# A change to a kernel

A Trainium2 kernel in raw Bass. Each change is traced through the code before it is run; then its result is given, and at the end why.

## The inputs

From the reference program:

~~~python
D_MODEL = 1024
BATCH = 1
SEQ = 256
DEPTH = 1
N_ATTN_HEADS = 8
HEAD_DIM = 64
D_ATTN = N_ATTN_HEADS * HEAD_DIM
ROT_DIM = HEAD_DIM // 4
ROPE_THETA = 500000.0
MOBA_BLOCK = 256
MOBA_TOPK = 3
MOBA_Q_CHUNK = 32
N_SSM_HEADS = 16
SSM_HEAD_DIM = 64
D_SSM = N_SSM_HEADS * SSM_HEAD_DIM
SSM_GROUPS = 2
SSM_HEADS_PER_GROUP = N_SSM_HEADS // SSM_GROUPS
D_STATE = 128
CONV_K = 4
SSD_CHUNK = 256
D_CONV = D_SSM + 2 * SSM_GROUPS * D_STATE
DT_MIN = 0.001
DT_MAX = 0.1
D_MIX = D_ATTN + D_SSM
D_IN_PROJ = 3 * D_ATTN + D_SSM + D_CONV + N_SSM_HEADS
SPLIT_POINTS = (D_ATTN, 2 * D_ATTN, 3 * D_ATTN, 3 * D_ATTN + D_SSM, 3 * D_ATTN + D_SSM + D_CONV)
D_FF = 2816
FFN_RESIDUAL_WEIGHT = 0.5
EPS = 1e-6
kernel_name = "hymba_moba_ssd_macaron_layer"
_drawn_inputs = setup_inputs
def setup_inputs(seed: int = 0) -> dict:
    key = jax.random.key(seed)
    ks = jax.random.split(key, 20)
    f32 = jnp.float32
    def normal(k, shape, scale):
        return jax.random.normal(k, shape, f32) * scale
    def gain(k, shape):
        return 1.0 + 0.02 * jax.random.normal(k, shape, f32)
    dt_init = jnp.exp(jax.random.uniform(ks[9], (DEPTH, N_SSM_HEADS), f32,
                                         math.log(DT_MIN), math.log(DT_MAX)))
    return {
        "x": normal(ks[0], (BATCH, SEQ, D_MODEL), 1.0),
        "ffn1_norm": gain(ks[1], (DEPTH, D_MODEL)),
        "ffn1_w1": normal(ks[2], (DEPTH, D_MODEL, D_FF), D_MODEL ** -0.5),
        "ffn1_w3": normal(ks[3], (DEPTH, D_MODEL, D_FF), D_MODEL ** -0.5),
        "ffn1_w2": normal(ks[4], (DEPTH, D_FF, D_MODEL), D_FF ** -0.5),
        "mix_norm": gain(ks[5], (DEPTH, D_MODEL)),
        "w_in": normal(ks[6], (DEPTH, D_MODEL, D_IN_PROJ), D_MODEL ** -0.5),
        "conv_w": normal(ks[7], (DEPTH, CONV_K, D_CONV), CONV_K ** -0.5),
        "conv_b": normal(ks[8], (DEPTH, D_CONV), 0.01),
        "dt_bias": dt_init + jnp.log(-jnp.expm1(-dt_init)),
        "A_log": jnp.log(jax.random.uniform(ks[10], (DEPTH, N_SSM_HEADS), f32, 1.0, 16.0)),
        "D_skip": 1.0 + 0.1 * jax.random.normal(ks[11], (DEPTH, N_SSM_HEADS), f32),
        "attn_out_norm": gain(ks[12], (DEPTH, D_ATTN)),
        "ssd_out_norm": gain(ks[13], (DEPTH, D_SSM)),
        "w_out": normal(ks[14], (DEPTH, D_MIX, D_MODEL), D_MIX ** -0.5),
        "ffn2_norm": gain(ks[15], (DEPTH, D_MODEL)),
        "ffn2_w1": normal(ks[16], (DEPTH, D_MODEL, D_FF), D_MODEL ** -0.5),
        "ffn2_w3": normal(ks[17], (DEPTH, D_MODEL, D_FF), D_MODEL ** -0.5),
        "ffn2_w2": normal(ks[18], (DEPTH, D_FF, D_MODEL), D_FF ** -0.5),
        "final_norm": gain(ks[19], (D_MODEL,)),
    }
def setup_inputs(seed=0):
    import zlib
    import numpy as np
    out = dict(_drawn_inputs(seed))
    spreads = {}
    factors = {'ffn1_norm': 4.797,
     'conv_b': 7.336,
     'attn_out_norm': 6.924,
     'ssd_out_norm': 4.88,
     'ffn2_norm': 8.0,
     'final_norm': 2.846}
    for name, (base, spread) in spreads.items():
        noise = np.random.default_rng([zlib.crc32(name.encode()), seed]).standard_normal(out[name].shape)
        drawn = base * np.exp(spread * noise) if base else spread * noise
        out[name] = jnp.asarray(drawn.astype(out[name].dtype))
    for name, factor in factors.items():
        out[name] = (out[name] * factor).astype(out[name].dtype)
    return out
~~~

## The kernel

This version passes the check below. Parts that the changes do not touch are left out, as marked.

~~~python
from contextlib import ExitStack
import numpy as np
import concourse.bass as bass
from concourse import mybir
P = 128
SEQ, D, F = 256, 1024, 2816
TT = SEQ // P
KD = D // P
HEADS, HD, ROT = 8, 64, 16
D_ATTN = HEADS * HD
SH, SP_, GROUPS = 16, 64, 2
D_SSM = SH * SP_
# ... lines 13 to 15 left out
D_MIX = D_ATTN + D_SSM
# ... lines 17 to 28 left out
M_CHUNK = {"z0": 0, "q": 16, "k": 20, "z1": 24, "v": 28}
M_CONV, M_OUT = 4, 32
CHUNK_COL = {"q": 0, "k": D_ATTN, "v": 2 * D_ATTN, "z0": 3 * D_ATTN, "z1": 3 * D_ATTN + 512}
OUT_ROWS = (4, 5, 6, 7, 8, 9, 10, 11, 0, 1, 2, 3)
MIX_HALVES = 12 + 4 * len(CHUNKS) + 12
MIX_UNITS = MIX_HALVES // 2
MIX_HALF0 = 4 * FI
MIX_SLOT = (4, 5, 2, 3, 0, 1)
FFN_SLOT = ((0, 1, 3, 5), (2, 3, 0, 1))
SPLIT_LEFT, SPLIT_REST = 4, (2, 5)
FFN_UNIT0 = (0, MIX_UNIT0 + MIX_UNITS)
FFN_HALF0 = (0, MIX_HALF0 + MIX_HALVES)
T1, T3, T2, T4 = range(4)
S1, S2, S3, S4 = range(4)
P_BANK = {1: 4, 2: 0, 3: 1, 4: 2, 5: 5, 6: 6, 7: 7}
GU_BANK = 3
C_ID, C_TRI, C_MASK, C_COS, C_SIN, C_SEL, C_AHEAD, C_END = 0, 128, 384, 512, 544, 576, 592, 848
LEAST = -3.0e38
DT_ROWS = 3 * SH
def mix_row(r):
    return {0: 4, 1: 8, 2: 0}[r // 4] + r % 4
def shape_constants():
    c = np.zeros((P, C_END), np.float32)
    c[:, C_ID:C_ID + P] = np.eye(P)
    c[:, C_TRI:C_TRI + P] = np.triu(np.ones((P, P)))
    c[:, C_TRI + P:C_TRI + 2 * P] = 1.0
    c[:, C_MASK:C_MASK + P] = np.where(np.triu(np.ones((P, P))) > 0, 0.0, MASKED)
    inv = (np.float32(THETA) ** (-np.arange(0, ROT, 2, dtype=np.float32) / np.float32(ROT))).astype(np.float32)
    ang = np.arange(SEQ, dtype=np.float32)[:, None] * inv[None, :]
    cos, sin = (f(ang).astype(np.float32).reshape(TT, P, ROT // 2).transpose(1, 0, 2) for f in (np.cos, np.sin))
    c[:, C_COS:C_COS + TT * ROT] = np.concatenate([cos, cos], -1).reshape(P, -1)
    c[:, C_SIN:C_SIN + TT * ROT] = np.concatenate([-sin, sin], -1).reshape(P, -1)
    c[:, C_AHEAD + P:C_AHEAD + 2 * P] = np.where(np.tril(np.ones((P, P))) > 0, 0.0, MASKED)
    for r in range(SH):
        c[[r, 2 * SH + r], C_SEL + r] = 1.0
    return c
def build(nc, x_in, w1s, w3s, w2s, norms, w_in, conv_w, conv_b, dt_bias, A_log, D_skip,
          attn_norm, ssd_norm, w_out, consts, out):
    f32, f32r = mybir.dt.float32, mybir.dt.float32r
    ALU, ACT, AX = mybir.AluOpType, mybir.ActivationFunctionType, mybir.AxisListType
    with ExitStack() as ctx:
        def sb(name, shape, dtype=f32):
            return ctx.enter_context(nc.sbuf_tensor(name, shape, dtype))
        def sem(name):
            return ctx.enter_context(nc.semaphore(name))
        raw = sb("raw", [P, RAW_SLOTS, 2 * HALF])
        w_hi = sb("w_hi", [P, HALF_SLOTS, HALF], f32r)
        w_lo = sb("w_lo", [P, HALF_SLOTS, HALF], f32r)
        x = sb("x", [P, TT, D])
        hT_hi = sb("hT_hi", [P, 12, SEQ], f32r)
        hT_lo = sb("hT_lo", [P, 12, SEQ], f32r)
        normed = sb("normed", [P, TT, D_MIX])
        norm_w = sb("norm_w", [P, 2, D])
        mix_w = sb("mix_w", [P, D_MIX])
        cst = sb("cst", [P, C_END])
        ident_r = sb("ident_r", [P, P], f32r)
        mask_r = sb("mask_r", [P, P], f32r)
        select_r = sb("select_r", [P, SH], f32r)
        small = sb("small", [P, 2, SH])
        conv_rows = sb("conv_rows", [(TAPS + 1) * CT, P])
        conv_p = sb("conv_p", [P, TAPS + 1, CT])
        wdt = sb("wdt", [P, KD, SH])
        wdt_parts = sb("wdt_parts", [P, KD, DT_ROWS], f32r)
        sumsq = sb("sumsq", [P, 2, 10])
        mean_sq = sb("mean_sq", [P, 10])
# ... lines 94 to 101 stand in the diff
        dtT = sb("dtT", [DT_ROWS, SEQ])
        conv_acc = sb("conv_acc", [P, 4, SEQ])
        silu_g = conv_acc[:, 0, :]
        x_tok = sb("x_tok", [P, TT, D_SSM])
        z_silu = sb("z_silu", [P, TT, D_SSM])
        dts = sb("dts", [P, 8, TT, SH])
        csT = sb("csT", [P, 384], f32r)
        cb = sb("cb", [P, GROUPS, 384])
        decay = sb("decay", [P, 2, 384])
        mix_m = sb("mix_m", [P, 2, 384])
        cs_rows = mix_m[:, 0, 0:TT * P].rearrange("p (t c) -> p t c", t=TT)
        tok_rows = sb("tok_rows", [P, 3, TT, D_ATTN])
        q_tok, k_tok, v_tok = (tok_rows[:, j, :, :] for j in range(3))
        gu = q_tok[:, 0, :].rearrange("p (j l) -> p j l", j=2)
        rot_t = v_tok[:, 0, 0:SEQ].rearrange("p (t h r) -> p t h r", t=TT, h=HEADS)
        with ExitStack() as mixer:
            xbc, qT, kT = (mixer.enter_context(nc.sbuf_tensor(name, shape, f32)) for name, shape in (
                ("xbc", [P, CT, SEQ]), ("qT", [P, HEADS // 2, SEQ]), ("kT", [P, HEADS // 2, SEQ])))
        sums_hi = sb("sums_hi", [P, 3, 512], f32r)
        sums_lo = sb("sums_lo", [P, 3, 512], f32r)
        asum_hi = sb("asum_hi", [P, 4, P], f32r)
        asum_lo = sb("asum_lo", [P, 4, P], f32r)
        sb("mixer_rest", [P, 1024])
        w2_sum = x_tok[:, :, :].rearrange("p t d -> p (t d)").rearrange("p (b c) -> p b c", b=4)
        asum = q_tok[:, 1, :].rearrange("p (b c) -> p b c", b=4)
        raw_odd = tok_rows[:, 1:3, :, :].rearrange("p j t d -> p (j t d)")
        probs = decay
        probsT = xbc[:, :, :].rearrange("p c l -> p (c l)").rearrange("p (h l) -> p h l", h=HEADS)
        row_max = sb("row_max", [P, HEADS, TT])
        row_bias = sb("row_bias", [P, HEADS, TT])
        row_sum = sb("row_sum", [P, TT, HEADS])
        row_inv = sb("row_inv", [P, TT, HEADS])
        bank = ctx.enter_context(nc.psum_tensor("bank", [P, 8, 512], f32))
        G_BANK, U_BANK = 4, 5
        PAIR_T_BANK = 6
        T_BANKS = (6, 7)
        ident, tri = cst[:, C_ID:C_ID + P], cst[:, C_TRI:C_TRI + SEQ]
        cos_t = cst[:, C_COS:C_COS + TT * ROT].rearrange("p (t r) -> p t r", t=TT)
        sin_t = cst[:, C_SIN:C_SIN + TT * ROT].rearrange("p (t r) -> p t r", t=TT)
        ahead = cst[:, C_AHEAD:C_AHEAD + SEQ]
        skip16, alog16 = (small[:, j, :] for j in range(2))
        x_loaded = [sem(f"x_loaded{j}") for j in range(2 * TT)]
        ident_loaded = sem("ident_loaded")
        first_loaded = [sem(f"first_loaded{k}") for k in range(2)]
        top_loaded = [[sem(f"top_loaded{odd}{k}") for k in range(2)] for odd in range(2)]
        top_hi_ready = sem("top_hi_ready")
        top_ready = sem("top_ready")
        zeros_ready = sem("zeros_ready")
        ones_ready = sem("ones_ready")
        rows_cleared = sem("rows_cleared")
        norm_spread = sem("norm_spread")
        first_weighed = sem("first_weighed")
        consts_loaded = sem("consts_loaded")
        params_loaded = sem("params_loaded")
        mix_w_loaded = sem("mix_w_loaded")
        norm_loaded = [sem(f"norm_loaded{n}") for n in range(4)]
        raw_loaded = [sem(f"raw_loaded{s}") for s in range(RAW_SLOTS)]
        hi_ready = sem("hi_ready")
        half_ready = sem("half_ready")
        half_used = sem("half_used")
        consts_r = sem("consts_r")
        wdt_hi_ready = sem("wdt_hi_ready")
        wdt_ready = sem("wdt_ready")
        x_ready = sem("x_ready")
        sq_ready = sem("sq_ready")
# ... lines 167 to 170 left out
        pool_step = sem("pool_step")
# ... lines 172 to 309 left out
            def load_x(t, c):
                cols = slice(c * 512, (c + 1) * 512)
                sp.dma_start(x[:, t, cols], x_in[t * P:(t + 1) * P, cols]).then_inc(x_loaded[2 * t + c], 16)
            load_x(0, 0)
            load_x(0, 1)
            for odd in range(2):
                for low in range(2):
                    for kind in range(2):
                        src = (w1s, w3s)[kind][0].rearrange("(k p) f -> p k f", p=P)[:, 4 * low:4 * low + 4, odd * P:(odd + 1) * P]
                        done = (raw_loaded[kind] if odd else first_loaded[kind]) if low else top_loaded[odd][kind]
                        sp.dma_start(rows_src(odd, kind, low), src).then_inc(done, 16)
            load_x(1, 0)
            load_x(1, 1)
            def gate_up_loads(n, i):
                for kind in range(2):
                    sp.wait_ge(half_ready, 4 * i + (FFN_HALF0[n] - 4 + 2 + kind + 1))
                    ffn_load(sp, n, i, kind)
            def w2_load(n, i, odd, wait=True):
                if wait:
                    sp.wait_ge(corner_ready, i + (PAIRS * n - 1))
                src = w2s[n].rearrange("(t p) d -> p t d", p=P)[:, bass.ts(i, 2), :]
                sp.dma_start(w2_raw(n, odd).rearrange("p (t d) -> p t d", t=2), src).then_inc(
                    raw_odd_loaded if odd else raw_loaded[(FFN_UNIT0[n] + 2) % RAW_SLOTS], 16)
            for n in range(2):
                if n == 0:
                    w2_load(0, 0, 0, False)
                else:
                    for kind in range(3):
                        u = MIX_UNITS - 3 + kind
                        sp.wait_ge(half_ready, MIX_HALF0 + 2 * u + 2)
                        if kind < 2:
                            ffn_load(sp, 1, 0, kind)
                        else:
                            w2_load(1, 0, 0, False)
                gate_up_loads(n, 1)
                w2_load(n, 1, 1, False)
                if n == 0:
                    sp.dma_start(cst[:, P:], consts[:, P:]).then_inc(consts_loaded, 16)
                gate_up_loads(n, 2)
                with sp.Fori(2, FI - 2, 2) as i:
                    w2_load(n, i, 0)
                    gate_up_loads(n, i + 1)
                    w2_load(n, i + 1, 1)
                    gate_up_loads(n, i + 2)
                w2_load(n, FI - 1, 0)
                if n == 0:
                    for u in range(2):
                        sp.wait_ge(half_ready, MIX_HALF0 - 1 + u)
                        mix_load(sp, u)
                if n == 0:
                    sp.wait_ge(last_ready, 2)
                    mix_load(sp, 2)
                    for u in range(3, MIX_UNITS):
                        sp.wait_ge(half_ready, MIX_HALF0 + 2 * (u - 3) + 2)
                        mix_load(sp, u)
            for t, c in ((0, 0), (0, 1), (1, 0)):
                sp.wait_ge(scaled_right if c else scaled_left, 6 + t + 1)
                cols = slice(c * 512, (c + 1) * 512)
                sp.dma_start(out[t * P:(t + 1) * P, cols], normed[:, t, cols]).then_inc(out_stored, 16)
            sp.wait_ge(out_stored, 16 * 2 * TT)
        @block.gpsimd
        def _(pool):
            steps = [0]
            def step(ins):
                steps[0] += 1
# ... lines 375 to 382 stand in the diff
                r = 2 * (n % 2) + t
                pool.wait_ge(sq_ready, sq_count(n, t) + 1)
                pool.tensor_scalar(mean_sq[:, r:r + 1], sumsq[:, 0, r:r + 1], EPS, None, ALU.add).then_inc(left_mean_ready, 1)
            def mean_power(n, t):
                r = 2 * (n % 2) + t
                pool.wait_ge(mean_ready, 2 * n + t)
                pool.tensor_tensor(rstd[:, r:r + 1], row_mean[:, r:r + 1], minus_half[:, :], ALU.pow).then_inc(rstd_ready, 1)
            def row_rstd(n, t):
                left_mean(n, t)
                mean_power(n, t)
            def weigh_first():
                left = slice(0, 512)
                pool.wait_ge(norm_loaded[3], 16)
                pool.wait_ge(x_ready, 9)
                pool.tensor_tensor(normed[:, 0, left], x[:, 0, left], norm_w[:, 1, left], ALU.mult).then_inc(out_weighed, 1)
            def scale_weighed():
                left = normed[:, 0, 0:512]
                pool.wait_ge(out_weighed, 1)
                pool.wait_ge(rstd_ready, rstd_count(3) + 1)
                pool.tensor_scalar(left, left, rstd[:, 2:3], None, ALU.mult).then_inc(scaled_left, 1)
            def mix_rstd(col, order):
                pool.wait_ge(sq_ready, order)
                m = mean_sq[:, col:col + 1]
                step(pool.tensor_scalar(m, sumsq[:, 0, col:col + 1], 1.0 / 512, EPS, ALU.mult, ALU.add))
                pool.tensor_tensor(rstd[:, col:col + 1], m, minus_half[:, :], ALU.pow).then_inc(rstd_ready, 1)
            def rotate(tok):
                v = tok[:, :, :].rearrange("p t (h d) -> p t h d", h=HEADS)
                for t in range(TT):
                    r = v[:, t, :, 0:ROT]
                    sn = sin_t[:, t, :].unsqueeze(1).to_broadcast([P, HEADS, ROT])
                    cs = cos_t[:, t, :].unsqueeze(1).to_broadcast([P, HEADS, ROT])
                    hr = ROT // 2
                    pool.tensor_tensor(rot_t[:, t, :, 0:hr], r[:, :, hr:ROT], sn[:, :, 0:hr], ALU.mult)
                    step(pool.tensor_tensor(rot_t[:, t, :, hr:ROT], r[:, :, 0:hr], sn[:, :, hr:ROT], ALU.mult))
                    step(pool.tensor_tensor(r, r, cs, ALU.mult))
                    pool.tensor_tensor(r, r, rot_t[:, t, :, :], ALU.add).then_inc(rotated, 1)
            def softplus():
                v, e, w, p, dt = (dts[:, j, :, :] for j in (0, 2, 4, 5, 6))
                pool.wait_ge(atanh_arg, 1)
                step(pool.tensor_tensor(w, e, e, ALU.mult))
                step(pool.tensor_scalar(p, w, 1.0 / 15, None, ALU.mult))
                for k in (13, 11, 9, 7, 5, 3):
                    step(pool.tensor_scalar(p, p, 1.0 / k, None, ALU.add))
                    step(pool.tensor_tensor(p, p, w, ALU.mult))
                step(pool.tensor_scalar(p, p, 1.0, 2.0, ALU.add, ALU.mult))
                step(pool.tensor_tensor(p, p, e, ALU.mult))
                step(pool.tensor_scalar(v, v, 0.0, None, ALU.max))
                step(pool.tensor_tensor(dt, p, v, ALU.add))
                pool.wait_ge(neg_a_ready, 1)
                step(pool.tensor_scalar(w, dt, -1.0, None, ALU.mult))
                pool.tensor_tensor(w, w, dts[:, 3, 0, :].unsqueeze(1).to_broadcast([P, TT, SH]),
                                   ALU.mult).then_inc(a_ready, 1)
            def fold(n):
                for j, (t, c, part) in enumerate(((0, 0, T4), (0, 1, T1), (1, 1, T3), (1, 0, T3))):
                    if j == 0:
                        pool.wait_ge(fold_copied, n + 1)
                    if j in (1, 2):
                        pool.wait_ge(fold_sum, 4 * n + j)
                    if j == 3 and n == 0:
                        continue
                    xs = x[:, t, c * 512:(c + 1) * 512]
                    pool.tensor_tensor(xs, w2_sum[:, part, :], xs, ALU.add).then_inc(folded, 1)
            def params_loads():
                pool.dma_start(wdt[:, :, :], w_in[:, D_IN - SH:D_IN].rearrange("(k p) f -> p k f", p=P)).then_inc(params_loaded, 16)
                pool.dma_start(conv_rows[0:TAPS * CT, :], conv_w.rearrange("k (c p) -> (k c) p", p=P)).then_inc(params_loaded, 16)
# ... lines 448 to 451 left out
                pool.dma_start(norm_w[:, 1, :], norms[1].partition_broadcast(P)).then_inc(norm_loaded[1], 16)
                pool.dma_start(mix_w[:, 0:D_ATTN], attn_norm.partition_broadcast(P)).then_inc(mix_w_loaded, 16)
                pool.dma_start(mix_w[:, D_ATTN:], ssd_norm.partition_broadcast(P)).then_inc(mix_w_loaded, 16)
# ... lines 455 to 464 left out
            pool.dma_start(norm_w[:, 0, :], norms[2].partition_broadcast(P)).then_inc(norm_loaded[2], 16)
            pool.wait_ge(scaled_right, 4)
            pool.dma_start(norm_w[:, 1, :], norms[3].partition_broadcast(P)).then_inc(norm_loaded[3], 16)
# ... lines 468 to 492 left out
        def _(act):
# ... lines 494 to 521 left out
            def square_x(n, t, c):
# ... lines 523 to 525 left out
                act.activation(z_silu[:, t, cols], x[:, t, cols], ACT.Square, scale=D ** -0.5,
# ... lines 527 to 613 left out
                ffn_hi(n, 3, 0, 0)
                left_hi(n, 2, 0)
                sum4_hi(n, 2)
                ffn_hi(n, 3, 0, 1)
                act.wait_ge(gate_done, looped(n, 2, 1) + 1)
                ffn_hi(n, 3, 1, 0)
                silu(n, 2, 1)
                ffn_hi(n, 3, 1, 1)
                product_hi(n, 2, 1)
            def last_step(n):
                i = FI - 1
                second_hi(n, i - 1, 1)
                silu(n, i, 0)
                product_hi(n, i, 0)
                for j in range(2):
                    last_hi(n, j)
                fold_copy(n)
                if n == 0:
                    mix_hi(0)
                silu(n, i, 1)
                product_hi(n, i, 1)
            def pair_silu(n, t):
                act.wait_ge(pair_done, 2 * n + t + 1)
                g = bank[:, t, :].rearrange("p (j c) -> p j c", j=2)[:, :, 0:P]
                dst = z_silu[:, t, 0:2 * P].rearrange("p (j c) -> p j c", j=2)
                act.activation(dst, g, ACT.Silu).then_inc(pair_silu_ready, 1)
            def first_pair(n):
                left_hi(n, 0, 0)
                pair_silu(n, 0)
                if n == 0:
                    corner_hi(n, 0, 0)
                else:
                    sum4_hi(n, 0)
                    corner_hi(n, 0, 0)
                act.wait_ge(pair_used, n + 1)
                ffn_hi(n, 1, 0, 0)
                sums_hi_part(n, 0)
                if n == 0:
                    sum4_hi(n, 0)
                pair_silu(n, 1)
                ffn_hi(n, 1, 0, 1)
                ffn_hi(n, 1, 1, 0)
                act.wait_ge(pair_T, 2 * n + 2)
                both = bank[:, PAIR_T_BANK, :].rearrange("p (j l) -> p j l", j=2)
                act.activation(gu_hi[:, :, :], both, ACT.Copy)
                act.activation(gu, both, ACT.Copy).then_inc(pair_copied, 1)
                ffn_hi(n, 1, 1, 1)
            def second_pair(n):
                silu(n, 1, 0)
                asum_hi_part(n, 0)
                product_hi(n, 1, 0, P)
                left_hi(n, 1, 1)
                ffn_hi(n, 2, 0, 0)
                sum4_hi(n, 1)
                ffn_hi(n, 2, 0, 1)
                silu(n, 1, 1)
                product_hi(n, 1, 1)
                ffn_hi(n, 2, 1, 0)
                ffn_hi(n, 2, 1, 1)
            def ffn_steps(n):
                first_pair(n)
                second_pair(n)
                third_pair(n)
                ffn_step(n, 3, 1)
                with act.Fori(4, FI - 2, 2) as i:
# ... lines 679 to 687 stand in the diff
            rows_hi(0, 0, 0)
            hT_hi_part(1, T_BANKS[0], 0, 0)
            rows_hi(0, 1, 0)
            hT_hi_part(2, T_BANKS[1], 4, 0)
            rows_hi(0, 0, 1)
            rows_hi(0, 1, 1)
            for low in range(2):
                rows_hi(1, 0, low)
                rows_hi(1, 1, low)
            for c in range(2):
                act.wait_ge(x_loaded[2 + c], 16)
                square_x(0, 1, c)
            first_scale(1, 1)
            norm_hi(0, 1)
            ffn_steps(0)
            mix_hi(1)
            act.wait_ge(params_loaded, 16 * 6)
            act.activation(wdt_parts[:, :, 0:SH], wdt[:, :, :], ACT.Copy).then_inc(wdt_hi_ready, 1)
            act.activation(wdt_parts[:, :, SH:2 * SH], wdt[:, :, :], ACT.Copy).then_inc(wdt_hi_ready, 1)
            mix_hi(2)
            square_x(1, 0, 0)
            square_x(1, 0, 1)
            scale_right(1, 0)
            square_x(1, 1, 0)
            norm_hi(1, 0)
            square_x(1, 1, 1)
            mix_hi(3)
            act.wait_ge(consts_loaded, 16)
            act.activation(ident_r[:, :], ident, ACT.Copy).then_inc(consts_r, 1)
            act.activation(mask_r[:, :], cst[:, C_MASK:C_MASK + P], ACT.Copy).then_inc(consts_r, 1)
            act.activation(select_r[:, :], cst[:, C_SEL:C_SEL + SH], ACT.Copy).then_inc(consts_r, 1)
            norm_hi(1, 1)
            mix_hi(4)
            mix_hi(5)
            act.wait_ge(conv_rows_T, 1)
            act.activation(conv_p[:, :, :], bank[:, G_BANK, 0:(TAPS + 1) * CT].rearrange("p (k c) -> p k c", c=CT),
                           ACT.Copy).then_inc(conv_p_ready, 1)
            def chunk_out(c, t, func, dst):
                if c == "z0" and t == 0:
                    act.wait_ge(z0_first, 1)
                else:
                    act.wait_ge(half_used, M_CHUNK[c] + 4)
                act.activation(dst[:, t, :], bank[:, chunk_bank(c) + t, :], func).then_inc(proj_out, 1)
            def first_tap(j):
                act.wait_ge(half_used, M_CONV + j + 1)
                if j == 0:
                    act.wait_ge(conv_p_ready, 1)
                if j >= 4:
                    act.wait_ge(xbc_ready, j - 3)
                c = CONV_ORDER[j]
                act.activation(conv_acc[:, j % 4, :], bank[:, conv_bank(j), 0:SEQ], ACT.Identity,
                               bias=conv_p[:, TAPS, c:c + 1], scale=conv_p[:, TAPS - 1, c:c + 1]).then_inc(tap_ready, 1)
            def conv_silu(j):
                act.wait_ge(taps_done, j + 1)
                act.activation(xbc[:, CONV_ORDER[j], :], conv_acc[:, j % 4, :], ACT.Silu).then_inc(xbc_ready, 1)
            def x_tok_out(j):
                for t in range(TT):
                    act.wait_ge(xT_done, TT * j + t + 1)
                    act.activation(x_tok[:, t, j * 512:(j + 1) * 512], bank[:, 6 + t, :], ACT.Copy).then_inc(x_tok_ready, 1)
            def decay_exp(h):
                act.wait_ge(bc_done, h + 1)
                if h >= 2:
                    act.wait_ge(m_ready, 2 * (h - 1))
                for s, (a, b) in enumerate(((0, 256), (256, 384))):
                    act.activation(decay[:, h % 2, a:b], bank[:, 4 + h % 2, a:b], ACT.Exp,
# ... lines 753 to 868 left out
        def _(dve):
            steps = [0]
            def step(ins):
                steps[0] += 1
                ins.then_inc(dve_step, 1)
                dve.wait_ge(dve_step, steps[0])
# ... lines 875 to 907 left out
            def weigh_x(n, t, c):
                if t == 0:
                    dve.wait_ge(norm_loaded[n], 16)
                dve.wait_ge(x_ready, 4 * (n - 1) + 2 * t + c + 1)
                cols = slice(c * 512, (c + 1) * 512)
                dve.tensor_tensor(normed[:, t, cols], x[:, t, cols], norm_w[:, n % 2, cols], ALU.mult).then_inc(weighed, 1)
# ... lines 914 to 918 left out
            def norm_half(n, t, c):
                if t == 0:
                    dve.wait_ge(norm_loaded[n], 16)
                dve.wait_ge(rstd_ready, rstd_count(n) + t + 1)
                r, cols = 2 * (n % 2) + t, slice(c * 512, (c + 1) * 512)
                return dve.scalar_tensor_tensor(normed[:, t, cols], x[:, t, cols], rstd[:, r:r + 1], norm_w[:, n % 2, cols],
# ... lines 925 to 1046 left out
                product_lo(n, 2, 1)
            def last_step(n):
                i = FI - 1
                second_lo(n, i - 1, 1)
                up_silu(n, i, 0)
                product_lo(n, i, 0)
                for j in range(2):
                    last_lo(n, j)
                if n == 0:
                    mix_lo(0)
                up_silu(n, i, 1)
                product_lo(n, i, 1)
                fold_sums(n)
            def pair_mul(n, t):
                dve.wait_ge(pair_silu_ready, 2 * n + t + 1)
                gu_tok, s = (v[:, t, 0:2 * P].rearrange("p (j c) -> p j c", j=2) for v in (normed, z_silu))
                u = bank[:, t, :].rearrange("p (j c) -> p j c", j=2)[:, :, P:2 * P]
                dve.tensor_tensor(gu_tok, u, s, ALU.mult).then_inc(pair_gu_ready, 1)
            def first_pair(n):
                pair_sums(n, 0, 0)
                pair_sum4(n, 0, 0)
                pair_mul(n, 0)
                if n == 0:
                    ffn_lo(n, 1, 0, 0)
                    left_lo(n, 0, 0)
                    corner_lo(n, 0, 0)
                    pair_mul(n, 1)
                    sum4_lo(n, 0)
                else:
                    left_lo(n, 0, 0)
                    sum4_lo(n, 0)
                    corner_lo(n, 0, 0)
                    ffn_lo(n, 1, 0, 0)
                    sums_lo_part(n, 0)
                    pair_mul(n, 1)
                ffn_lo(n, 1, 0, 1)
                ffn_lo(n, 1, 1, 0)
                dve.wait_ge(pair_copied, n + 1)
                dve.tensor_tensor(gu_lo[:, :, :], gu, gu_hi[:, :, :].bitcast(f32), ALU.subtract).then_inc(gu_split, 2)
                operand_sums(n, 0)
                ffn_lo(n, 1, 1, 1)
            def second_pair(n):
                up_silu(n, 1, 0)
                if n == 0:
                    sums_lo_part(n, 0)
                asum_lo_part(n, 0)
                pair_sums(n, 1, 1)
                pair_sum4(n, 1, 1)
                product_lo(n, 1, 0, P)
                left_lo(n, 1, 1)
                ffn_lo(n, 2, 0, 0)
                sum4_lo(n, 1)
                ffn_lo(n, 2, 0, 1)
                up_silu(n, 1, 1)
                operand_sums(n, 1)
                ffn_lo(n, 2, 1, 0)
                product_lo(n, 1, 1)
                ffn_lo(n, 2, 1, 1)
            def ffn_steps(n):
                first_pair(n)
                second_pair(n)
                third_pair(n)
                ffn_step(n, 3, 1)
                with dve.Fori(4, FI - 2, 2) as i:
                    ffn_step(n, i, 0)
# ... lines 1112 to 1118 stand in the diff
            dve.wait_ge(x_loaded[0], 16)
            first_weigh(0, 0)
            dve.wait_ge(norm_spread, 2)
            dve.wait_ge(rstd_ready, 1)
            dve.scalar_tensor_tensor(normed[:, 0, right], x[:, 0, right], rstd[:, 0:1], bank[:, 3, :],
                                     ALU.mult, ALU.mult).then_inc(scaled_right, 1)
            rows_lo(0, 0, 0).then_inc(top_ready, 1)
            hT_lo_part(1, T_BANKS[0], 0, 0)
            rows_lo(0, 1, 0).then_inc(top_ready, 1)
            hT_lo_part(2, T_BANKS[1], 4, 0)
            for kind in range(2):
                rows_lo(0, kind, 1).then_inc(half_ready, 1)
            for kind in range(2):
                rows_lo(1, kind, 0).then_inc(top_ready, 1)
            for kind in range(2):
                rows_lo(1, kind, 1).then_inc(half_ready, 1)
            for c in range(2):
                dve.wait_ge(x_loaded[2 + c], 16)
            first_weigh(1, 0)
            first_weigh(1, 1)
            dve.wait_ge(rstd_ready, 2)
            left = normed[:, 1, 0:512]
            dve.wait_ge(first_weighed, 2)
            dve.tensor_scalar(left, left, rstd[:, 1:2], None, ALU.mult).then_inc(scaled_left, 1)
            norm_lo(0, 1)
            ffn_steps(0)
            mix_lo(1)
            update_x(1, 0, 0)
            fold_right(0, 0)
            update_x(1, 0, 1)
            weigh_x(1, 0, 0)
            weigh_x(1, 0, 1)
            fold_left()
            scale_left(1, 0)
            update_x(1, 1, 0)
            fold_right(0, 1)
            update_x(1, 1, 1)
            norm_lo(1, 0)
            mix_lo(2)
            scale_both(1, 1)
            mix_lo(3)
            norm_lo(1, 1)
            dve.wait_ge(wdt_hi_ready, 2)
            dve.tensor_tensor(wdt_parts[:, :, 2 * SH:], wdt[:, :, :], wdt_parts[:, :, 0:SH].bitcast(f32),
                              ALU.subtract).then_inc(wdt_ready, 1)
            mix_lo(4)
            mix_lo(5)
            v, ncs = (dts[:, j, :, :] for j in (0, 7))
            def softplus_argument():
                dve.wait_ge(dt_done, 1)
                step(dve.tensor_copy(v, bank[:, 6, 0:TT * SH].rearrange("p (t h) -> p t h", t=TT)))
                dve.scalar_tensor_tensor(dts[:, 1, :, :], v, -1.0, v, ALU.mult, ALU.min).then_inc(dt_arg, 1)
            def atanh_argument():
                e, w, p = (dts[:, j, :, :] for j in (2, 4, 5))
                dve.wait_ge(dt_exp, 1)
                step(dve.tensor_scalar(w, e, 2.0, None, ALU.add))
                step(dve.reciprocal(p, w))
                dve.tensor_tensor(e, e, p, ALU.mult).then_inc(atanh_arg, 1)
            def cumsum_out():
                dve.wait_ge(cs_done, 1)
                cs = bank[:, 6, 0:TT * SH].rearrange("p (t h) -> p t h", t=TT)
                dve.tensor_copy(cs_rows[:, :, 0:SH], cs).then_inc(cs_tok_ready, 1)
                dve.tensor_copy(cs_rows[:, :, 2 * SH:3 * SH], cs).then_inc(cs_tok_ready, 1)
                dve.wait_ge(cs_tok_ready, 2)
                step(dve.tensor_scalar(ncs, cs_rows[:, :, 0:SH], -1.0, None, ALU.mult))
            def cumsum_T_out():
                dve.wait_ge(csT_done, 1)
                step(dve.tensor_copy(csT[:, :], bank[:, 7, 0:384]))
# ... lines 1187 to 1189 left out
            def conv_taps(j0):
                dve.wait_ge(tap_ready, j0 + 2)
                done = {}
                for s in (1, 2, 3):
                    for j in (j0, j0 + 1):
# ... lines 1195 to 1197 left out
                        ins = dve.scalar_tensor_tensor(acc[:, s:SEQ], u[:, 0:SEQ - s],
# ... lines 1199 to 1229 left out
            def mix_scale(col, cols, count):
                dve.wait_ge(mix_w_loaded, 32)
                for t in range(TT):
                    dve.wait_ge(rstd_ready, count + t + 1)
                    dve.scalar_tensor_tensor(normed[:, t, cols], normed[:, t, cols], rstd[:, col + t:col + t + 1],
                                             mix_w[:, cols], ALU.mult, ALU.mult).then_inc(scaled, 1)
            def score_max(h):
# ... lines 1237 to 1242 left out
                step(dve.tensor_tensor_reduce(kept[:, 128:384], s[:, 128:384], ahead[:, :], 1.0, LEAST,
                                              ALU.add, ALU.max, row_max[:, h, 1:2]))
                dve.tensor_scalar(row_bias[:, h, :], row_max[:, h, :], -(HD ** -0.5), None, ALU.mult).then_inc(max_ready, 1)
            def attention_out():
                dve.wait_ge(probs_ready, 2 * HEADS)
                step(dve.reciprocal(row_inv[:, :, :], row_sum[:, :, :]))
# ... lines 1249 to 1330 left out
        def _(pe):
# ... lines 1332 to 1393 left out
                    for t in range(TT):
                        pair_transposes(n, t)
                gate_or_up(n, i, 0, 1)
                down_first(n, i - 1)
                gate_or_up(n, i, 1, 0)
                gate_or_up(n, i, 1, 1)
                down_second(n, i - 1)
            def pair_product(n, t, odd):
                s, other = FFN_SLOT[n][2 * odd:2 * odd + 2]
                dst = bank[:, t, odd * 2 * P:(odd + 1) * 2 * P].rearrange("p (w c) -> p w c", w=2)
                for k in range(KD):
                    if odd == 0 and k % 4 == 0:
                        pe.wait_ge(hT_ready, hT_count(2 * n) + 2 * t + k // 4 + 1)
                    if n + t == 0 and k == 0:
                        pe.wait_ge(top_ready, 2 * odd + 2)
                    if n + t == 0 and k == 4:
                        pe.wait_ge(half_ready, 2 * odd + 2)
                    last = three(dst, hT(k, tok(t)), tuple(w[:, s:other + 1:other - s, k * P:(k + 1) * P] for w in (w_hi, w_lo)),
                                 k == 0, k == KD - 1)
                return last
            def pair_transposes(n, t):
                pe.wait_ge(pair_gu_ready, 2 * n + t + 1)
                for j in range(2):
                    a = j * SEQ + t * P
                    last = pe.transpose(bank[:, PAIR_T_BANK, a:a + P], normed[:, t, j * P:(j + 1) * P], ident)
                last.then_inc(pair_T, 1)
            def keep_clock(count, b=U_BANK):
                for _ in range(count):
                    pe.matmul(bank[:, b, 0:P], ident, ident, start=True, stop=True)
            def ffn(n):
                h0 = FFN_HALF0[n]
                if n == 0:
                    norm_transposes(0, 0)
                    keep_clock(4)
                    pair_product(n, 0, 0)
                    pair_product(n, 0, 1).then_inc(pair_done, 1)
                    norm_transposes(0, 1)
                    keep_clock(3)
                else:
                    pe.wait_ge(half_ready, h0 + 2)
                    pair_product(n, 0, 0)
                    norm_transposes(2 * n, 1)
                    pe.wait_ge(half_ready, h0 + 4)
                    pair_product(n, 0, 1).then_inc(pair_done, 1)
                pair_product(n, 1, 0).then_inc(pair_used, 1)
                pair_product(n, 1, 1).then_inc(pair_done, 1)
                gate_up_down(n, 1)
                with pe.Fori(2, FI - 1) as i:
                    gate_up_down(n, i)
                gate_up_down(n, FI - 1)
                down_last(n)
            def transpose_rows(t, col, bank_n):
                for k in range(4):
                    last = pe.transpose(bank[:, bank_n, k * P:(k + 1) * P],
                                        normed[:, t, col + k * P:col + (k + 1) * P], ident)
                last.then_inc(transposed, 1)
            def norm_transposes(n, t):
                for j in range(2):
                    pe.wait_ge(scaled_right if j else scaled_left, 2 * n + t + 1)
                    if t:
                        pe.wait_ge(hT_ready, hT_count(n) + j + 1)
                    transpose_rows(t, 512 * j, T_BANKS[j])
            def warm_up():
                pe.wait_ge(zeros_ready, 1)
                zeros = cs_rows[:, 0, :]
# ... lines 1459 to 1465 stand in the diff
                              start=True, stop=True).then_inc(norm_spread, 1)
            warm_up()
            spread_norm()
            pe.wait_ge(ident_loaded, 16)
            keep_clock(2)
            ffn(0)
            def dt_product():
                pe.wait_ge(wdt_ready, 1)
                for k in range(KD):
                    h_hi, h_lo = hT(k, slice(0, SEQ))
                    pe.matmul(bank[0:DT_ROWS, 7, 0:SEQ], wdt_parts[:, k, :], h_hi, start=k == 0, stop=False,
                              skip_group_check=True)
                    last = pe.matmul(bank[0:SH, 7, 0:SEQ], wdt_parts[:, k, 0:SH], h_lo, start=False,
                                     stop=k == KD - 1, skip_group_check=True)
                last.then_inc(dtT_done, 1)
            def dt_transposes():
                pe.wait_ge(dtT_ready, 1)
                pe.wait_ge(consts_loaded, 16)
                for t in range(TT):
                    last = pe.matmul(bank[:, 6, t * SH:(t + 1) * SH], dtT[:, tok(t)], cst[0:DT_ROWS, C_SEL:C_SEL + SH],
                                     start=True, stop=True)
                last.then_inc(dt_done, 1)
            def conv_half(j):
                pe.wait_ge(half_ready, MIX_HALF0 + M_CONV + j + 1)
                if j >= 4:
                    pe.wait_ge(taps_done, j - 3)
                if j in (2, 3):
                    pe.wait_ge(proj_out, j - 1)
                columns_product(mix_half(M_CONV + j)[1], bank[:, conv_bank(j), :]).then_inc(half_used, 1)
            def cumsum():
                pe.wait_ge(a_ready, 1)
                a = dts[:, 4, :, :]
                pe.matmul(bank[:, 6, 0:SH], tri[:, 0:P], a[:, 0, :], start=True, stop=True)
                pe.matmul(bank[:, 6, SH:2 * SH], tri[:, P:SEQ], a[:, 0, :], start=True, stop=False)
                pe.matmul(bank[:, 6, SH:2 * SH], tri[:, 0:P], a[:, 1, :], start=False, stop=True).then_inc(cs_done, 1)
            def cumsum_T():
                pe.wait_ge(cs_tok_ready, 2)
                for j, t in enumerate((0, 1, 1)):
                    last = pe.transpose(bank[:, 7, j * P:(j + 1) * P], cs_rows[:, t, :], ident)
                last.then_inc(csT_done, 1)
            def cb_products():
                pe.wait_ge(xbc_ready, 4)
                for g in range(GROUPS):
                    b, c = xbc[:, 8 + g, :], xbc[:, 10 + g, :]
                    pe.matmul(bank[:, 4 + g, 0:SEQ], b[:, 0:P], c, start=True, stop=True)
                    pe.matmul(bank[:, 4 + g, SEQ:SEQ + P], b[:, P:SEQ], c[:, P:SEQ], start=True, stop=True).then_inc(cb_done, 1)
            def x_transposes(j):
                pe.wait_ge(xbc_ready, 4 + 4 * (j + 1))
                if j == 1:
                    pe.wait_ge(x_tok_ready, 2)
                else:
                    pe.wait_ge(csT_ready, 1)
                for t in range(TT):
                    for k in range(4):
                        last = pe.transpose(bank[:, 6 + t, k * P:(k + 1) * P], xbc[:, 4 * j + k, tok(t)], ident)
                    last.then_inc(xT_done, 1)
            def chunk_part(m, t):
                b, q, slot = chunk_bank(chunk_of(m)), m % 4, mix_half(m)[1]
                for k in range(2):
                    last = three(bank[:, b + t, :], hT(2 * q + k, tok(t)),
                                 tuple(w[:, slot, k * 512:(k + 1) * 512] for w in (w_hi, w_lo)),
                                 q == 0 and k == 0, q == 3 and k == 1)
                return last
            def first_chunk():
                pe.wait_ge(params_loaded, 16 * 6)
# ... lines 1531 to 1743 left out
def kernel(**inputs):
# ... lines 1745 to 1757 left out
    out = nc.dram_tensor("out_x", (SEQ, D), mybir.dt.float32, kind="ExternalOutput").ap()
# ... lines 1759 to 1763 left out
    return r.results[0]["out_x"].reshape(1, SEQ, D)
~~~

## The check

Each version is built for the chip and then run in the instruction-level simulator with its race detector on. The run must end, and the outputs must be finite and agree with the reference within bounds. A version can fail by a data race, a semaphore race, a deadlock, NaN or inf, wrong values, a read of memory that it has not written, or a refusal by the build. The simulator fills memory that was never written with NaN and refuses most reads of bytes that still belong to an earlier tile.

## Change 1, to the kernel above

~~~diff
--- before.py
+++ after.py
@@ -94,8 +94,9 @@
         rstd = sb("rstd", [P, 10])
         row_mean = sb("row_mean", [P, 4])
         minus_half = sb("minus_half", [P, 1])
-        norm_rows = norm_w[:, 0, :]
-        ones_rows = mix_w[:, D:D + P]
+        ROW = 96
+        norm_rows = norm_w[0:ROW + 1, 0, :]
+        ones_rows = mix_w[0:ROW + 1, D:D + P]
         gu_hi = sb("gu_hi", [P, 2, SEQ], f32r)
         gu_lo = sb("gu_lo", [P, 2, SEQ], f32r)
         bias_col = sb("bias_col", [DT_ROWS, 1])
@@ -375,8 +376,10 @@
                 ins.then_inc(pool_step, 1)
                 pool.wait_ge(pool_step, steps[0])
             pool.memset(cs_rows[:, :, :], 0.0).then_inc(zeros_ready, 1)
-            step(pool.memset(ones_rows, 0.0))
-            pool.memset(ones_rows[0:1, :], 1.0).then_inc(ones_ready, 1)
+            pool.memset(ones_rows[0:ROW, :], 0.0).then_inc(ones_ready, 1)
+            pool.wait_ge(zeros_ready, 1)
+            pool.memset(ones_rows[ROW:ROW + 1, :], 1.0).then_inc(ones_ready, 1)
+            pool.wait_ge(ones_ready, 2)
             step(pool.memset(minus_half[:, :], -0.5))
             step(pool.memset(bias_col[:, :], 0.0))
             def left_mean(n, t):
@@ -679,9 +682,8 @@
                     ffn_step(n, i, 0)
                     ffn_step(n, i + 1, 1)
                 last_step(n)
+            act.dma_start(norm_rows[ROW:ROW + 1, :], norms[0].rearrange("(a d) -> a d", a=1)).then_inc(norm_loaded[0], 16)
             act.dma_start(cst[:, C_ID:C_ID + P], consts[:, C_ID:C_ID + P]).then_inc(ident_loaded, 16)
-            act.wait_ge(rows_cleared, 1)
-            act.dma_start(norm_rows[0:1, :], norms[0].rearrange("(a d) -> a d", a=1)).then_inc(norm_loaded[0], 16)
             act.wait_ge(x_loaded[0], 16)
             square_x(0, 0, 0)
             first_scale(0, 0)
@@ -1112,7 +1114,7 @@
                     ffn_step(n, i + 1, 1)
                 last_step(n)
             right = slice(512, 1024)
-            dve.memset(norm_rows, 0.0).then_inc(rows_cleared, 1)
+            dve.memset(norm_rows[0:ROW, :], 0.0).then_inc(rows_cleared, 1)
             dve.wait_ge(x_loaded[1], 16)
             dve.tensor_tensor_reduce(z_silu[:, 0, right], x[:, 0, right], x[:, 0, right], 1.0 / D, EPS,
                                      ALU.mult, ALU.add, sumsq[:, 1, 0:1]).then_inc(sq_ready, 1)
@@ -1459,7 +1461,8 @@
                 for _ in range(3):
                     pe.matmul(bank[:, U_BANK, 0:P], zeros, zeros, start=True, stop=True)
             def spread_norm():
-                pe.wait_ge(ones_ready, 1)
+                pe.wait_ge(ones_ready, 2)
+                pe.wait_ge(rows_cleared, 1)
                 pe.wait_ge(norm_loaded[0], 16)
                 for c in range(2):
                     pe.matmul(bank[:, 2 + c, :], ones_rows, norm_rows[:, c * 512:(c + 1) * 512],
~~~

### Trace

1. The hunks in order.
   - Buffers: `ROW = 96`. `norm_rows` shrinks from 128 partitions of `norm_w` slot 0 to partitions 0..96, shape [97, 1024]. `ones_rows` shrinks to `mix_w[0:97, 1024:1152]`, shape [97, 128].
   - Pool: the stepped clear plus a one in row 0 becomes a clear of rows 0..95 (`ones_ready` +1), a wait on `zeros_ready`, a one in row 96 (`ones_ready` +1), and a wait for `ones_ready` 2.
   - Scalar queue: the norm DMA goes to row 96, is issued before the identity load, and loses `act.wait_ge(rows_cleared, 1)`.
   - Vector: the memset covers rows 0..95 only and still increments `rows_cleared`.
   - PE: `spread_norm` waits for `ones_ready` 2 and `rows_cleared` 1, then `norm_loaded[0]` 16.

2. Shapes and bounds. `mix_w` is [128, D_MIX] with D_MIX = 512 + 1024 = 1536, so columns 1024:1152 fit. `norm_w` is [P, 2, D], so `norm_w[0:97, 0, :]` is [97, 1024]. `ones_rows[96:97, :]` and `norm_rows[96:97, :]` are the last row of each view. The views are bounded by ROW + 1 = 97, so nothing runs past the edge. No allocation grows.

3. Can the matmul take K = 97? The stationary operand is `ones_rows` [97, 128], the moving one `norm_rows[:, c*512:(c+1)*512]` [97, 512], and the output `bank[:, 2 + c, :]` is [128, 512] fp32, exactly one 2 KiB bank. Both operands start at partition 0 and cover the same partitions. A contraction below 128 is already in use: `dt_transposes` contracts over DT_ROWS = 48 rows with 128 output columns. Both operands keep their dtype. Nothing here makes the operand illegal.

4. Is each of the 97 rows written before PE reads it?
   - `ones_rows` 0..95: `pool.memset(ones_rows[0:ROW, :], 0.0)`; row 96: `pool.memset(ones_rows[ROW:ROW + 1, :], 1.0)`.
   - `norm_rows` 0..95: `dve.memset(norm_rows[0:ROW, :], 0.0)`; row 96: the DMA from `norms[0]`, [1, 1024] on both sides.
   Partitions 97..127 are now never written at this point. Does anything read them? The contraction stops at partition 96 because both views stop there, so NaN in rows 97..127 is not multiplied. The first printed later use of those bytes is a write: `norm_w[:, 0, :]` from `norms[2]` and `mix_w[:, D_ATTN:]` by `partition_broadcast`, each over all 128 partitions.

5. Value. Column d of the product on every partition is the sum over r of ones[r] * norm[r, d] = 95 + 1 = 96 zero products plus 1.0 * norm[0][d]. That equals what row 0 gave before. `dve.scalar_tensor_tensor(... bank[:, 3, :] ...)` still receives the norm broadcast.

6. Do the two Pool memsets race? They touch rows 0..95 and row 96, which are disjoint. The Trainium skill's GPSIMD reference says consecutive Pool instructions are not a barrier between the Q7 cores, and that core k owns partitions 16k..16k+15. Rows 0..95 belong to cores 0..5 and row 96 to core 6, so neither write overlays the other and no order between them is required. In the old form row 0 was written twice, which is what `step` closed; the overlap is gone with it.

7. Can the wait on `ones_ready` be met early? Two increments of 1 are printed, one per memset, and `pe.wait_ge(ones_ready, 2)` needs both, whichever completes first. The value 1 has no waiter now. Pool's own `pool.wait_ge(ones_ready, 2)` follows the second memset in its stream, so both increments are already issued. `pool.wait_ge(zeros_ready, 1)` is met by the preceding `pool.memset(cs_rows[:, :, :], 0.0).then_inc(zeros_ready, 1)`. Neither Pool wait depends on another engine, so no cycle arises.

8. Neighbours on Pool: `steps[0]` is counted inside `step`, and one `step` call has been removed, so the later targets drop by one along with the increments. `step(pool.memset(minus_half[:, :], -0.5))` now waits for 1, and the `bias_col` memset for 2. No printed line of another engine waits on `pool_step`; the left-out lines cannot be decided.

9. The removed wait on the scalar queue. The DMA formerly overwrote row 0 after the Vector memset of all rows, which required `rows_cleared`. Now the DMA writes partition 96 and the memset partitions 0..95. Do their bytes meet? The memset ends at partition 95, so they share none, and the two may run in either order.

10. What did that wait carry onward? Before, PE learned that the memset was done through scalar → DMA → `norm_loaded[0]`. That chain is cut, since the DMA no longer follows the memset. The direct `pe.wait_ge(rows_cleared, 1)` replaces it, with `dve.memset(...).then_inc(rows_cleared, 1)` as its one printed increment. The DMA's own landing is covered by `pe.wait_ge(norm_loaded[0], 16)`: the Trainium skill's DMA page says only the full 16 means all data has landed, and no second DMA on this semaphore is printed.

11. Can the start-up deadlock? Vector issues the memset as its first printed body instruction, before `dve.wait_ge(x_loaded[1], 16)`; scalar issues its norm DMA with no wait; Pool's memsets wait only on Pool. PE runs `warm_up()` after `zeros_ready`, then `spread_norm`, so every wait is fed by work that does not need PE. Vector waits `norm_spread` 2 only later, and each of PE's two matmuls increments it once, for c = 0 and 1.

12. Reuse after the read. The later DMAs into `norm_w[:, 0, :]` and `mix_w` must follow PE's reads. Their gates are partly in left-out lines and are untouched. Does the cut chain weaken them against the memset or the norm DMA? PE now waits on both writes before its matmuls, so anything ordered after `norm_spread` is also ordered after them.

13. Legality of the partition-96 writes. The Pool memset starts at 96, a quadrant start, for one partition, and the Vector memset starts at 0 for 96. Neither has a PSUM operand or a second input. The DMA source is contiguous in DRAM, and its destination steps partitions only in dim 0. Reordering the norm load ahead of `ident_loaded` changes no count, as each DMA has its own semaphore.

14. Weighing. The riskiest new access is PE's read of `norm_rows` rows 0..95 after the scalar wait was removed; `pe.wait_ge(rows_cleared, 1)` closes it. Unwritten rows 97..127 stay outside the 97-row contraction, and `ones_ready` 2 covers both Pool memsets. No fault was found on the printed lines, so the forecast is that the version passes.

Verdict before the run: it passes the check (chance of passing: 91 in 100).

### Result

The version passed the check. It also gave the right result on a Trainium2 chip.

## Why change 1 passed

A near version failed with a data race:

~~~text
RaceCondition: Serialization hazard (Pool instruction with Q7 core 0 writing SBUF partitions 96-111 then Pool instruction with Q7 core 6 writing SBUF partitions 96-111): the earlier instruction is Pool instruction #7 and engine Pool is only synchronized with Pool instructions through #5 when the current instruction issues; two Q7 cores both reading, or both writing, the same 16 SBUF partitions at the same time can corrupt data and hang the Pool engine (seen on trn2 hardware). Make the Pool engine wait for the earlier instruction's completion before it issues the current one.
Earlier instruction:
[cut]
~~~

From that version to this one:

~~~diff
--- before.py
+++ after.py
@@ -380,4 +380,5 @@
             pool.wait_ge(zeros_ready, 1)
             pool.memset(ones_rows[ROW:ROW + 1, :], 1.0).then_inc(ones_ready, 1)
+            pool.wait_ge(ones_ready, 2)
             step(pool.memset(minus_half[:, :], -0.5))
             step(pool.memset(bias_col[:, :], 0.0))
~~~

The rule, from the message and the counting of Q7 cores from the operand's start partition: two cores must not write the same 16 partitions at once. `pool.memset(ones_rows[ROW:ROW + 1, :], 1.0)` starts at 96, so its core 0 writes there. Its neighbours that start at 0 and cover all 128 partitions reach 96-111 through core 6.

Two waits separate them. `pool.wait_ge(zeros_ready, 1)` finishes the `cs_rows` clear first. `pool.wait_ge(ones_ready, 2)` finishes the row write before `step(pool.memset(minus_half[:, :], -0.5))`. The clear of rows 0..95 uses cores 0 to 5 and stays off 96-111.

The near version lacked only the second wait. Its message names core 0, then core 6, on 96-111, with Pool synchronized only through #5; the pair is likely the row memset and the `minus_half` memset. Before the change, every printed start-up Pool memset began at partition 0, so one partition kept one core, and `step` ordered the two writes of row 0.

The moved norm load is safe for other reasons: it writes row 96, the Vector memset writes 0..95, and PE waits for `rows_cleared` and `norm_loaded[0]`. Rows 97..127 lie outside the 97-row contraction.

The trace in hindsight. The forecast was right, but the Pool risk was closed by a wrong cause. Steps 4, 9 and 10 soundly settled initialization and the removed scalar wait.

Step 6 is false in "row 96 to core 6": that memset starts at 96, so its core 0 writes it. Step 7 saw both Pool waits only as satisfiable, not as what keeps core 0 and core 6 apart; step 14 accordingly named PE's read as riskiest.

Step 3 is false in "with 128 output columns": `bank[:, 6, t * SH:(t + 1) * SH]` has 16 columns on 128 partitions.

The pass settles step 3's doubt about 97 rows. Steps 8 and 12 rested partly on left-out lines.

To carry over. When a Pool instruction is moved to a start partition other than 0, count its Q7 cores from that start and check that completion waits or an explicit drain separate it from Pool neighbours in which another core reads the same 16 partitions that it reads, or writes the same 16 that it writes, even when they write different buffers.
